# A change to a kernel

A Trainium2 kernel in Tile for eight cores. Each change is traced through the code before it is run; then its result is given, and at the end why.

## The inputs

From the reference program:

~~~python
D_MODEL = 1024
BATCH = 1
SEQ = 1024
DEPTH = 2
N_META = 16
N_MIXERS = 2
RMS_EPS = 1e-6
MLA_HEADS = 8
QK_NOPE = 128
QK_ROPE = 64
V_HEAD = 128
Q_LORA = 384
KV_LORA = 256
MLA_WIDTH = MLA_HEADS * V_HEAD
ROPE_BASE = 10000.0
Q_BLOCK = 128
MASK_VALUE = -1e30
LRU_WIDTH = 1024
LRU_BLOCKS = 4
LRU_BLOCK = LRU_WIDTH // LRU_BLOCKS
CONV_WIDTH = 4
LRU_C = 8.0
kernel_name = 'mla_rglru_interleaved_hybrid'
_drawn_inputs = setup_float32
def setup_float32(seed: int = 0) -> dict:
    key = jax.random.key(0)
    ks = jax.random.split(key, 24)
    n_a = (DEPTH + 1) // 2
    n_b = DEPTH // 2
    d = D_MODEL
    f32 = jnp.float32
    def nrm(k, shape, fan_in):
        return jax.random.normal(k, shape, f32) * (fan_in ** -0.5)
    def gain(k, shape):
        return 1.0 + 0.01 * jax.random.normal(k, shape, f32)
    a_in_cols = Q_LORA + KV_LORA + QK_ROPE + MLA_WIDTH
    u0 = jax.random.uniform(ks[17], (n_b, LRU_WIDTH), f32, minval=0.9, maxval=0.999)
    s0 = u0 ** (1.0 / LRU_C)
    lam = jnp.log(s0) - jnp.log1p(-s0)
    return {
        'x': jax.random.normal(ks[0], (BATCH, SEQ, d), f32),
        'meta_tokens': jax.random.normal(ks[1], (N_META, d), f32),
        'a_norm_g': gain(ks[2], (n_a, d)),
        'a_w_in': nrm(ks[3], (n_a, d, a_in_cols), d),
        'a_q_norm_g': gain(ks[4], (n_a, Q_LORA)),
        'a_kv_norm_g': gain(ks[5], (n_a, KV_LORA)),
        'a_w_uq': nrm(ks[6], (n_a, Q_LORA, MLA_HEADS * (QK_NOPE + QK_ROPE)), Q_LORA),
        'a_w_ukv': nrm(ks[7], (n_a, KV_LORA, MLA_HEADS * (QK_NOPE + V_HEAD)), KV_LORA),
        'a_w_out': nrm(ks[8], (n_a, MLA_WIDTH, d), MLA_WIDTH),
        'b_norm_g': gain(ks[9], (n_b, d)),
        'b_w_in': nrm(ks[10], (n_b, d, 2 * LRU_WIDTH), d),
        'b_conv_w': nrm(ks[11], (n_b, CONV_WIDTH, LRU_WIDTH), CONV_WIDTH),
        'b_conv_b': 0.01 * jax.random.normal(ks[12], (n_b, LRU_WIDTH), f32),
        'b_w_rg': nrm(ks[13], (n_b, LRU_BLOCKS, LRU_BLOCK, LRU_BLOCK), LRU_BLOCK),
        'b_b_rg': 0.01 * jax.random.normal(ks[14], (n_b, LRU_WIDTH), f32),
        'b_w_ig': nrm(ks[15], (n_b, LRU_BLOCKS, LRU_BLOCK, LRU_BLOCK), LRU_BLOCK),
        'b_b_ig': 0.01 * jax.random.normal(ks[16], (n_b, LRU_WIDTH), f32),
        'b_lam': lam,
        'b_w_out': nrm(ks[18], (n_b, LRU_WIDTH, d), LRU_WIDTH),
        'final_norm_g': gain(ks[19], (d,)),
    }
def setup_float32(seed=0):
    import zlib
    import numpy as np
    out = dict(_drawn_inputs(seed))
    spreads = {}
    factors = {'a_norm_g': 8.0,
     'a_q_norm_g': 8.0,
     'a_kv_norm_g': 8.0,
     'b_norm_g': 40.448,
     'b_b_rg': 64.0,
     'b_b_ig': 64.0,
     'final_norm_g': 181.113,
     'b_conv_b': 41.364}
    for name, (base, spread) in spreads.items():
        noise = np.random.default_rng([zlib.crc32(name.encode()), seed]).standard_normal(out[name].shape)
        drawn = base * np.exp(spread * noise) if base else spread * noise
        out[name] = __import__('jax').numpy.asarray(drawn.astype(out[name].dtype))
    for name, factor in factors.items():
        out[name] = (out[name] * factor).astype(out[name].dtype)
    return out
def setup_inputs():
    return {k: jnp.asarray(v).astype(jnp.bfloat16) for k, v in setup_float32(0).items()}
~~~

## The kernel

This version passes the check below.

~~~python
from contextlib import ExitStack
import numpy as np
from concourse import mybir, bass
from concourse.libnrt import PhysicalAddress, get_dma_mask_from_physical, logical_to_physical_core_id
BF = mybir.dt.bfloat16
F16 = mybir.dt.float16
F32 = mybir.dt.float32
ALU = mybir.AluOpType
AF = mybir.ActivationFunctionType
AX = mybir.AxisListType
G = [list(range(8))]
ALLAX = ("core_a", "core_b", "hbm")
W = 144
EPS = 1e-6
SC = 192.0 ** -0.5
def input_shard_spec():
    return {
        "a_w_uq": (None, None, ALLAX),
        "a_w_ukv": (None, None, ALLAX),
    }
def _rope_rows(pos):
    inv = 10000.0 ** (-np.arange(0, 64, 2, dtype=np.float64) / 64)
    ang = np.outer(inv, pos.astype(np.float64))
    c, s = np.cos(ang), np.sin(ang)
    cos = np.concatenate([c, c], 0)
    sin = np.concatenate([-s, s], 0)
    return cos, sin
def _consts():
    pc = np.zeros((8, 128, 330), np.float16)
    for r in range(8):
        cos, sin = _rope_rows(np.arange(128 * r, 128 * r + W))
        pc[r, :, 0:W] = np.concatenate([cos, cos], 0)
        pc[r, :, W:2 * W] = np.concatenate([sin, sin], 0)
        m = (np.arange(8) < r).astype(np.float32)
        ma = m.copy(); ma[0] = 0
        mb = 1 - m; mb[0] = 0
        pc[r, 0:16, 288:304] = np.eye(16) * float(r != 0)
        pc[r, 32:48, 288:304] = np.eye(16) * float(r == 0)
        pc[r, :, 304:312] = ma
        pc[r, :, 312:320] = mb
        pc[r, :, 320:328] = m
        pc[r, :, 328] = float(r == 0)
    cos, sin = _rope_rows(np.arange(1040))
    qt = np.concatenate([cos, sin], 0).astype(np.float16)
    ca = np.zeros((128, 400), np.float32)
    ca[:, 0:128] = np.eye(128)
    q, k = np.meshgrid(np.arange(128), np.arange(128), indexing="ij")
    ca[:, 128:256] = np.where(k <= q, 0, -1e30)
    ca[:, 256:384] = 1.0
    q, k = np.meshgrid(np.arange(128), np.arange(16), indexing="ij")
    ca[:, 384:400] = np.where((q < 112) | (k <= q - 112), 0, -1e30)
    return pc, qt, ca
def kernel(tc, ins, outs):
    nc = tc.nc
    out = outs[0]
    pcn, qtn, can = _consts()
    import ml_dtypes
    pc_d = nc.inline_tensor(pcn, "pc_tab")
    qt_d = nc.inline_tensor(qtn, "qt_tab")
    ca_d = nc.inline_tensor(can.astype(ml_dtypes.bfloat16), "ca_tab")
    V, S, P, T, D = nc.vector, nc.scalar, nc.gpsimd, nc.tensor, nc.sync
    with tc.sbuf_pool(name="sb", bufs=1) as sb, tc.sbuf_pool(name="wk", bufs=2) as wk, \
            tc.psum_pool(name="ps", bufs=1) as ps:
        def st(shape, dt, name):
            return sb.tile(shape, dt, name=name)
        paS = ExitStack()
        pa = paS.enter_context(tc.sbuf_pool(name="pa", bufs=1))
        def sA(shape, dt, name):
            return pa.tile(shape, dt, name=name)
        def sB(shape, dt, name):
            return pb_.tile(shape, dt, name=name)
        def psS():
            return ps.tile([128, 1024], F32, name="pS", tag="pS", bufs=3)
        def psX():
            return ps.tile([128, 512], F32, name="pX", tag="pX", bufs=1)
        def psT():
            return ps.tile([128, 1024], F16, name="pT", tag="pT", bufs=1)
        rot = [0]
        def psG():
            rot[0] += 1
            return psS() if rot[0] % 4 else psX()
        def behind(load, trig):
            tc.add_manual_dep(load.ins, trig.ins.name, SYNC, reason="bulk load behind the exchange")
        onr = st([128, W], F16, "onr")
        P.memset(onr[:], 1.0)
        wz = st([128, 512], BF, "wz")
        V.memset(wz[:], 0.0)
        def warm(n):
            pw = psX()
            for _ in range(n):
                T.matmul(pw[:], lhsT=wz[:, 0:128], rhs=wz[:], start=True, stop=True)
        warm(18)
        class Act:
            users, cur = [], None
            def __getattr__(self, n):
                return getattr(nc.scalar, n)
            def activation(self, out, in_, func, **k):
                r = nc.scalar.activation(out, in_, func, **k)
                if func in (AF.Ln, AF.Exp, AF.Tanh, AF.Sqrt):
                    tc.add_manual_dep(r.ins, Act.cur.ins.name, NOSYNC, reason="act table")
                    Act.users.append(r)
                return r
            def table(self, name):
                r = nc.scalar.preload_act_table_set(name)
                for u in Act.users:
                    tc.add_manual_dep(r.ins, u.ins.name, NOSYNC, reason="act table")
                Act.users, Act.cur = [], r
        S = Act()
        SYNC = mybir.DependencyInfo(mybir.DependencyClass.Sync, mybir.DependencyReason.DATA)
        NOSYNC = mybir.DependencyInfo(mybir.DependencyClass.NoSync, mybir.DependencyReason.DATA)
        epc = st([128, 8], F32, "epc")
        for i_, v_ in enumerate((1024 * EPS, 384 * EPS, 256 * EPS, float(np.log(32.0)), EPS)):
            V.memset(epc[:, i_:i_ + 1], v_)
        def rsqrt(dst, src, e, b=None):
            S.activation(dst, src, AF.Ln, bias=epc[:, e:e + 1])
            if b is None:
                S.activation(dst, dst, AF.Exp, scale=-0.5)
            else:
                S.activation(dst, dst, AF.Exp, scale=-0.5, bias=epc[:, b:b + 1])
        pid = nc.sync.partition_id()
        xs = st([128, 1024], BF, "xs")
        xh = st([128, 1024], BF, "xh")
        V.memset(xh[:], 0.0)
        wina = sA([128, 8, 1728], BF, "wina")
        wina_v = ins["a_w_in"].rearrange("o (k p) n -> p (o k) n", p=128)
        S.dma_start(out=xh[32:48, :], in_=ins["meta_tokens"][:, :])
        S.dma_start(out=wina[:, 0:4, 384:704], in_=wina_v[:, 0:4, 384:704])
        x = ins["x"]
        D.dma_start(out=xs[:], in_=x[0, bass.ds(pid * 128, 128), :])
        pc = st([128, 330], F16, "pc")
        D.dma_start(out=xh[0:16, :], in_=x[0, bass.ds((pid * 128 + 1008) % 1024, 16), :])
        ca = st([128, 400], BF, "ca")
        prm = sA([128, 128], BF, "prm")
        prm2 = sA([128, 128], BF, "prm2")
        P.memset(prm[:], 0.0)
        P.memset(prm2[:], 0.0)
        brow = st([128, 2048], BF, "brow")
        rows = {}
        def prow(tile, eng, ti, names):
            off = 0
            for nm, n in names:
                src = ins[nm]
                if nm == "b_conv_w":
                    src = src.rearrange("o j (k p) -> (o j k) p", p=128)
                else:
                    src = src.rearrange("o (k p) -> (o k) p", p=128)
                eng.dma_start(out=tile[off:off + n, :], in_=src)
                rows[nm] = (ti, off, n)
                off += n
        prow(prm, P, 0, [("a_norm_g", 8), ("a_q_norm_g", 3), ("a_kv_norm_g", 2)])
        S.dma_start(out=ca[:], in_=ca_d[:, :])
        S.table("natural_log_exp_and_others")
        D.dma_start(out=pc[:], in_=pc_d[bass.ds(pid, 1), :, :].rearrange("o p c -> p (o c)"))
        prow(prm2, P, 1, [("b_norm_g", 8), ("b_conv_w", 32), ("b_conv_b", 8), ("b_lam", 8)])
        P.memset(brow[:], 0.0)
        P.dma_start(out=brow[0:1, 0:1024], in_=ins["b_b_rg"][:, :])
        P.dma_start(out=brow[0:1, 1024:2048], in_=ins["b_b_ig"][:, :])
        D.dma_start(out=wina[:, 4:8, 384:704], in_=wina_v[:, 4:8, 384:704])
        D.dma_start(out=wina[:, :, 0:384], in_=wina_v[:, :, 0:384])
        wukv = sA([128, 2, 256], BF, "wukv")
        D.dma_start(out=wukv[:], in_=ins["a_w_ukv"].rearrange("o (k p) n -> p (o k) n", p=128))
        wuq = sA([128, 3, 256], BF, "wuq")
        D.dma_start(out=wuq[:, :, 0:192], in_=ins["a_w_uq"].rearrange("o (k p) n -> p (o k) n", p=128))
        qt = sA([128, 1040], F16, "qt")
        D.dma_start(out=qt[:], in_=qt_d[:, :])
        D.dma_start(out=wina[:, :, 704:1472], in_=wina_v[:, :, 704:1472])
        wouta = st([128, 8, 1024], BF, "wouta")
        winb = st([128, 8, 2048], BF, "winb")
        winb_v = ins["b_w_in"].rearrange("o (k p) n -> p (o k) n", p=128)
        wrg = st([128, 8, 256], BF, "wrg")
        wig = st([128, 8, 256], BF, "wig")
        identb = ca[:, 0:128]
        ones = ca[:, 256:384]
        id16 = st([128, 128], F16, "id16")
        V.tensor_copy(id16[:], identb)
        is0 = st([128, 1], F32, "is0")
        V.tensor_copy(is0[:], pc[:, 328:329])
        pps = psG()
        T.matmul(pps[:, 0:128], lhsT=prm[:], rhs=identb, start=True, stop=True)
        prmT = st([128, 128], F32, "prmT")
        V.tensor_copy(prmT[:, 0:16], pps[:, 0:16])
        prmT2 = st([128, 128], F32, "prmT2")
        def pcol(nm):
            t, o, n = rows[nm]
            return (prmT, prmT2)[t][:, o:o + n]
        gqs = st([128, 5], F32, "gqs")
        V.tensor_scalar(gqs[:, 0:3], pcol("a_q_norm_g"), float(384 ** 0.5), None, ALU.mult)
        V.tensor_scalar(gqs[:, 3:5], pcol("a_kv_norm_g"), float(256 ** 0.5), None, ALU.mult)
        wkr = sA([128, 8, 256], BF, "wkr")
        P.tensor_copy(wkr[:, :, 0:64], wina[:, :, 640:704])
        V.tensor_copy(wkr[:, :, 64:128], wina[:, :, 640:704])
        for o, e_ in ((128, V), (192, P)):
            e_.tensor_copy(wkr[:, :, o:o + 32], wina[:, :, 672:704])
            e_.tensor_copy(wkr[:, :, o + 32:o + 64], wina[:, :, 640:672])
        junk = st([128, 1024], BF, "junk")
        junk2 = sA([128, 1024], BF, "junk2")
        ss = st([128, 4], F32, "ss")
        xn = sA([128, 1024], F16, "xn")
        xnh = sA([128, 1024], F16, "xnh")
        S.activation(junk[:], xs[:], AF.Square, accum_out=ss[:, 0:1])
        rsqrt(ss[:, 2:3], ss[:, 0:1], 0, 3)
        V.tensor_scalar(xn[:], xs[:], ss[:, 2:3], None, ALU.mult)
        ssh = st([128, 2], F32, "ssh")
        V.scalar_tensor_tensor(junk2[:, 0:512], xh[:, 0:512], 1.0, xh[:, 0:512], ALU.mult, ALU.mult, accum_out=ssh[:, 0:1])
        S.activation(junk2[:, 512:1024], xh[:, 512:1024], AF.Square, accum_out=ssh[:, 1:2])
        V.tensor_tensor(ss[:, 1:2], ssh[:, 0:1], ssh[:, 1:2], ALU.add)
        rsqrt(ss[:, 3:4], ss[:, 1:2], 0, 3)
        V.tensor_scalar(xnh[:], xh[:], ss[:, 3:4], None, ALU.mult)
        hnT = sA([128, 8, W], F16, "hnT")
        ga = pcol("a_norm_g")
        def groups(n):
            k = 0
            while k < n:
                yield k, min(3, n - k)
                k += 3
        def gview(pt, n):
            return pt[:, 0:n * W].rearrange("p (k t) -> p k t", t=W)
        for k0, n in groups(8):
            pt = psG()
            for i in range(n):
                k = k0 + i
                T.matmul(pt[:, i * W + 16:(i + 1) * W], lhsT=xn[:, k * 128:(k + 1) * 128], rhs=id16[:], start=True, stop=True)
                T.matmul(pt[:, i * W:i * W + 16], lhsT=xnh[:, k * 128:(k + 1) * 128], rhs=pc[:, 288:304], start=True, stop=True)
            V.tensor_tensor(hnT[:, k0:k0 + n, :], gview(pt, n), ga[:, k0:k0 + n].unsqueeze(2).to_broadcast([128, n, W]), ALU.mult)
        lat = sA([128, 6, W], F16, "lat")
        def latent(cols, w, nt):
            pt = psG()
            for i in range(nt):
                for k in range(8):
                    T.matmul(pt[:, i * W:(i + 1) * W], lhsT=w[:, k, cols + i * 128:cols + (i + 1) * 128], rhs=hnT[:, k, :],
                             start=(k == 0), stop=(k == 7))
            return pt
        def latnorm(pt, n, dst, gcol, dim):
            sq = wk.tile([128, 3, W], BF, name="sq")
            S.activation(sq[:, 0:n, :], gview(pt, n), AF.Square)
            pb = psX()
            for i in range(n):
                T.matmul(pb[:, 0:W], lhsT=ones, rhs=sq[:, i, :], start=(i == 0), stop=(i == n - 1))
            rs = wk.tile([128, W], F32, name="rs")
            rsqrt(rs[:], pb[:, 0:W], {384: 1, 256: 2}[dim])
            for i in range(n):
                V.scalar_tensor_tensor(lat[:, dst + i, :], pt[:, i * W:(i + 1) * W], gqs[:, gcol + i:gcol + i + 1], rs[:], ALU.mult, ALU.mult)
        latk = lat[:, 3:6, :].rearrange("p k t -> p (k t)")
        latq = lat[:, 0:3, :].rearrange("p k t -> p (k t)")
        gatk = sA([128, 8, 3 * W], F16, "gatk")
        gatq = sA([128, 8, 3 * W], F16, "gatq")
        ALLG = dict(replica_groups=G, shared_outs=[gatk[:], gatq[:]], sems=2)
        pkv = latent(384, wina, 2)
        pkr = latent(0, wkr, 2)
        latnorm(pkv, 2, 3, 3, 256)
        kt1 = sA([128, W], F32, "kt1")
        kt2 = sA([128, W], F32, "kt2")
        V.tensor_tensor(kt1[:], pkr[:, 0:W], pc[:, 0:W], ALU.mult)
        V.tensor_tensor(kt2[:], pkr[:, W:2 * W], pc[:, W:2 * W], ALU.mult)
        V.tensor_tensor(lat[:, 5, :], kt1[:], kt2[:], ALU.add)
        with tc.collective(**ALLG) as cc:
            nk = cc.remote_dma_broadcast_einops(gatk[:], latk, remote_sem=cc.sems[0], repeat="R p f -> S p R f")
            pq = latent(0, wina, 3)
            latnorm(pq, 3, 0, 0, 384)
            nq = cc.remote_dma_broadcast_einops(gatq[:], latq, remote_sem=cc.sems[1], repeat="R p f -> S p R f")
            cc.wait_inc(cc.sems[0], nk, acquire=[gatk[:]])
            cc.wait_inc(cc.sems[1], nq, acquire=[gatq[:]])
        tq = cc.triggers[-1]
        behind(D.dma_start(out=wina[:, :, 1472:1728], in_=wina_v[:, :, 1472:1728]), tq)
        behind(D.dma_start(out=wouta[:], in_=ins["a_w_out"].rearrange("o (k p) n -> p (o k) n", p=128)), tq)
        behind(D.dma_start(out=winb[:, :, 0:1024], in_=winb_v[:, :, 0:1024]), tq)
        behind(D.dma_start(out=wrg[:], in_=ins["b_w_rg"].rearrange("o g (kk p) j -> p (o g kk) j", p=128)), tq)
        behind(D.dma_start(out=wig[:], in_=ins["b_w_ig"].rearrange("o g (kk p) j -> p (o g kk) j", p=128)), tq)
        V.tensor_copy(wuq[:, :, 192:224], wuq[:, :, 160:192])
        V.tensor_copy(wuq[:, :, 224:256], wuq[:, :, 128:160])
        pps2 = psG()
        T.matmul(pps2[:, 0:128], lhsT=prm2[:], rhs=identb, start=True, stop=True)
        V.tensor_copy(prmT2[:], pps2[:, 0:128])
        gb32 = st([128, 8], F32, "gb32")
        V.tensor_scalar(gb32[:], pcol("b_norm_g"), 32.0, None, ALU.mult)
        convd = st([128, 32, 128], BF, "convd")
        cw = pcol("b_conv_w")
        for j in range(4):
            P.tensor_tensor(convd[:, 8 * j:8 * j + 8, :], identb.unsqueeze(1).to_broadcast([128, 8, 128]),
                            cw[:, 8 * j:8 * j + 8].unsqueeze(2).to_broadcast([128, 8, 128]), ALU.mult)
        S.table("exp_and_others")
        gsil = sA([128, 8, W], F16, "gsil")
        def gate(k0, n):
            pt = psG()
            for i in range(n):
                for k in range(8):
                    c = 704 + (k0 + i) * 128
                    T.matmul(pt[:, i * W:(i + 1) * W], lhsT=wina[:, k, c:c + 128], rhs=hnT[:, k, :], start=(k == 0), stop=(k == 7))
            th = wk.tile([128, 3, W], F32, name="th")
            S.activation(th[:, 0:n, :], gview(pt, n), AF.Tanh, scale=0.5)
            V.tensor_scalar(th[:, 0:n, :], th[:, 0:n, :], 0.5, 0.5, ALU.mult, ALU.add)
            V.tensor_tensor(gsil[:, k0:k0 + n, :], gview(pt, n), th[:, 0:n, :], ALU.mult)
        gate(0, 3)
        gate(3, 3)
        gk = gatk[:].rearrange("p r (k t) -> p r k t", t=W)
        gq = gatq[:].rearrange("p r (k t) -> p r k t", t=W)
        qn = sA([128, 1152], F16, "qn")
        qr = sA([128, 1152], F16, "qr")
        kn = sA([128, 1040], F16, "kn")
        kr = sA([128, 1040], F16, "kr")
        P.memset(qn[:, 0:112], 0.0)
        P.memset(qr[:, 0:112], 0.0)
        vv = sA([128, 9, 129], F16, "vv")
        P.memset(vv[:, :, 128:129], 1.0)
        prob = [sA([128, 1152], F16, f"prob{i}") for i in range(4)]
        for p_ in prob:
            P.memset(p_[:, 0:112], 0.0)
        gm = sA([128, 2, 128], F16, "gm")
        P.memset(gm[:], 0.0)
        orh = sA([128, 8, 128], F16, "orh")
        P.memset(orh[:], 0.0)
        V.tensor_copy(gm[:, :, 112:128], gk[:, 0, 0:2, 0:16])
        V.tensor_copy(kr[:, 0:16], gk[:, 0, 2, 0:16])
        V.tensor_copy(kr[:, 16:1040].rearrange("p (r t) -> p r t", t=128), gk[:, :, 2, 16:W])
        for c in range(2):
            pt = psG()
            for i in range(2):
                T.matmul(pt[:, 0:512], lhsT=wukv[:, i, 0:128], rhs=gk[:, 4 * c:4 * c + 4, i, 16:W], start=(i == 0), stop=(i == 1))
            S.copy(kn[:, 16 + 512 * c:16 + 512 * c + 512], pt[:, 0:512])
        for c in range(3):
            pt = psG()
            bl = range(1 + 4 * c, min(9, 5 + 4 * c)) if c < 2 else [0]
            for n_, b in enumerate(bl):
                for i in range(2):
                    l = gm[:, i, :] if b == 0 else gk[:, b - 1, i, 16:W]
                    T.matmul(pt[:, n_ * 128:(n_ + 1) * 128], lhsT=l, rhs=wukv[:, i, 128:256], start=(i == 0), stop=(i == 1))
            nb = len(bl)
            V.tensor_copy(vv[:, bl[0]:bl[0] + nb, 0:128], pt[:, 0:nb * 128].rearrange("p (b d) -> p b d", d=128))
        pm = psG()
        for i in range(2):
            T.matmul(pm[:, 0:16], lhsT=wukv[:, i, 0:128], rhs=gk[:, 0, i, 0:16], start=(i == 0), stop=(i == 1))
        S.copy(kn[:, 0:16], pm[:, 0:16])
        def qproj(c):
            pt = psG()
            for i in range(3):
                T.matmul(pt[:, 0:512], lhsT=wuq[:, i, 0:128], rhs=gq[:, 4 * c:4 * c + 4, i, 16:W], start=(i == 0), stop=(i == 2))
            S.copy(qn[:, 128 + 512 * c:128 + 512 * c + 512], pt[:, 0:512])
            pt = psG()
            for i in range(3):
                T.matmul(pt[:, 0:512], lhsT=wuq[:, i, 128:256], rhs=gq[:, 4 * c:4 * c + 4, i, 16:W], start=(i == 0), stop=(i == 2))
            V.tensor_tensor(qr[:, 128 + 512 * c:128 + 512 * c + 512], pt[:, 0:512], qt[:, 16 + 512 * c:16 + 512 * c + 512], ALU.mult)
        ob = sA([128, 9, 128], F16, "ob")
        order = [8, 7, 6, 5, 4, 3, 2, 1, 0]
        mxs = {}
        def scores(t):
            i = order[t]
            K = 16 + 128 * i
            pr = prob[t % 4]
            sS = psS()
            ql_ = qn[:, 128 * i:128 * i + 128]
            qr_ = qr[:, 128 * i:128 * i + 128]
            d0 = K - 128 if i else 0
            mx = wk.tile([128, 8], F32, name="mx", bufs=5)
            mxs[t] = mx
            chunks = ([(0, 16, psX()[:, 0:16])] if K > 1024 else [])
            o = 16 if chunks else 0
            for a in range(o, K, 512):
                b = min(a + 512, K)
                chunks.append((a, b, sS[:, a - o:b - o]))
            for ci, (a, b, sv) in enumerate(chunks):
                m0, m1 = max(a, d0), min(b, K)
                hasm = m1 > m0
                T.matmul(sv, lhsT=ql_, rhs=kn[:, a:b], start=True, stop=False)
                T.matmul(sv, lhsT=qr_, rhs=kr[:, a:b], start=False, stop=not hasm)
                if hasm:
                    mk = ca[:, 128 + m0 - d0:128 + m1 - d0] if i else ca[:, 384:400]
                    T.matmul(sv[:, m0 - a:m1 - a], lhsT=identb, rhs=mk, start=False, stop=True)
            n = len(chunks)
            for ci, (a, b, sv) in enumerate(chunks):
                V.tensor_reduce(mx[:, ci:ci + 1], sv, AX.X, ALU.max)
            if n == 3:
                V.tensor_tensor(mx[:, 0:1], mx[:, 0:1], mx[:, 1:2], ALU.max)
            if n == 1:
                V.tensor_scalar(mx[:, 4:5], mx[:, 0:1], -SC, None, ALU.mult)
            else:
                V.tensor_scalar(mx[:, 4:5], mx[:, 0:1], mx[:, n - 1:n], -SC, ALU.max, ALU.mult)
            S.activation(pr[:, 112 + o:112 + K], sS[:, 0:K - o], AF.Exp, bias=mx[:, 4:5], scale=SC)
            if o:
                S.activation(pr[:, 112:128], chunks[0][2], AF.Exp, bias=mx[:, 4:5], scale=SC)
        def transp(t):
            i = order[t]
            pr = prob[t % 4]
            pts = wk.tile([128, 1152], F16, name="pts", bufs=3)
            for c0, c1 in ((0, min(8, i + 1)), (8, i + 1)):
                if c1 <= c0:
                    continue
                pT = psT()
                for b in range(c0, c1):
                    T.transpose(pT[:, (b - c0) * 128:(b - c0 + 1) * 128], pr[:, b * 128:(b + 1) * 128], id16[:])
                h = (c0 + c1 + 1) // 2 if c1 - c0 > 3 else c1
                for b0, b1 in ((c0, h), (h, c1)):
                    if b1 > b0:
                        V.tensor_copy(pts[:, b0 * 128:b1 * 128], pT[:, (b0 - c0) * 128:(b1 - c0) * 128])
            return pts
        def pv(t, pts):
            i = order[t]
            mx = mxs[t]
            po = psX()
            for b in range(i + 1):
                T.matmul(po[:, 0:129], lhsT=pts[:, b * 128:(b + 1) * 128], rhs=vv[:, b, :], start=(b == 0), stop=(b == i))
            V.reciprocal(mx[:, 5:6], po[:, 128:129])
            if i > 2:
                S.activation(ob[:, i, :], po[:, 0:128], AF.Copy, scale=mx[:, 5:6])
            else:
                V.tensor_scalar(ob[:, i, :], po[:, 0:128], mx[:, 5:6], None, ALU.mult)
        def steps(ts):
            for t in ts:
                pts = transp(t)
                if t + 3 < 9:
                    scores(t + 3)
                pv(t, pts)
        with tc.manual_schedule(engines={mybir.EngineType.PE, mybir.EngineType.DVE, mybir.EngineType.Activation}):
            qproj(1)
            scores(0)
            qproj(0)
            pm = psX()
            for i in range(3):
                T.matmul(pm[:, 16:32], lhsT=wuq[:, i, 0:128], rhs=gq[:, 0, i, 0:16], start=(i == 0), stop=(i == 2))
            for i in range(3):
                T.matmul(pm[:, 32:48], lhsT=wuq[:, i, 128:256], rhs=gq[:, 0, i, 0:16], start=(i == 0), stop=(i == 2))
            S.copy(qn[:, 112:128], pm[:, 16:32])
            V.tensor_tensor(qr[:, 112:128], pm[:, 32:48], qt[:, 0:16], ALU.mult)
            scores(1)
            scores(2)
            steps(range(9))
        orx = sA([128, 8, 128], F16, "orx")
        with tc.collective(replica_groups=G, shared_outs=[orx[:], orh[96:128]], sems=1) as cc:
            n1 = cc.remote_dma_broadcast_einops(orx[:], ob[:, 1:9, :], remote_sem=cc.sems[0], rearrange="R p S f -> S p R f")
            n2 = cc.remote_dma_broadcast_einops(orh[96:128], ob[96:128, 0:8, :], remote_sem=cc.sems[0], rearrange="R p S f -> S p R f")
            cc.wait_inc(cc.sems[0], n1 + n2, acquire=[orx[:], orh[96:128]])
        behind(D.dma_start(out=winb[:, :, 1024:2048], in_=winb_v[:, :, 1024:2048]), cc.triggers[-1])
        gate(6, 2)
        S.table("natural_log_exp_and_others")
        yT = sA([128, 8, W], F16, "yT")
        for k0, n in groups(8):
            pt = psG()
            for i in range(n):
                k = k0 + i
                T.matmul(pt[:, i * W + 16:(i + 1) * W], lhsT=orx[:, k, :], rhs=id16[:], start=True, stop=True)
                T.matmul(pt[:, i * W:i * W + 16], lhsT=orh[:, k, :], rhs=id16[:, 112:128], start=True, stop=True)
            V.tensor_tensor(yT[:, k0:k0 + n, :], gview(pt, n), gsil[:, k0:k0 + n, :], ALU.mult)
        hg = st([128, 8, W], BF, "hg")
        h1b = st([128, 8, 128], BF, "h1b")
        sq1 = sA([128, 8, W], BF, "sq1")
        for k0, n in groups(8):
            pt = psG()
            for i in range(n):
                k = k0 + i
                o = slice(i * W, (i + 1) * W)
                for r in range(8):
                    T.matmul(pt[:, o], lhsT=wouta[:, r, k * 128:(k + 1) * 128], rhs=yT[:, r, :], start=(r == 0), stop=False)
                T.matmul(pt[:, i * W + 16:(i + 1) * W], lhsT=xs[:, k * 128:(k + 1) * 128], rhs=identb, start=False, stop=False)
                T.matmul(pt[:, i * W:i * W + 16], lhsT=xh[:, k * 128:(k + 1) * 128], rhs=pc[:, 288:304], start=False, stop=True)
            pv = gview(pt, n)
            V.tensor_tensor(hg[:, k0:k0 + n, :], pv, gb32[:, k0:k0 + n].unsqueeze(2).to_broadcast([128, n, W]), ALU.mult)
            S.activation(sq1[:, k0:k0 + n, :], pv, AF.Square)
            S.copy(h1b[:, k0:k0 + n, :], pv[:, :, 16:W])
        lam = pcol("b_lam")
        l1 = st([128, 8], F32, "l1")
        l2 = st([128, 8], F32, "l2")
        l3 = st([128, 8], F32, "l3")
        l4 = st([128, 8], F32, "l4")
        sp2 = st([128, 8], F32, "sp2")
        V.scalar_tensor_tensor(l1[:], lam, -1.0, lam, ALU.mult, ALU.min)
        S.activation(l1[:], l1[:], AF.Exp)
        V.tensor_scalar(l2[:], l1[:], 1.0, None, ALU.add)
        S.activation(l3[:], l2[:], AF.Ln)
        V.tensor_scalar(l4[:], l2[:], 1.0, None, ALU.is_equal)
        V.tensor_tensor(l3[:], l3[:], l4[:], ALU.add)
        V.scalar_tensor_tensor(l2[:], l2[:], 1.0, l4[:], ALU.subtract, ALU.add)
        V.reciprocal(l2[:], l2[:])
        V.tensor_tensor(l3[:], l3[:], l2[:], ALU.mult)
        V.tensor_tensor(l3[:], l3[:], l1[:], ALU.mult)
        V.tensor_scalar(l4[:], lam, -1.0, 0.0, ALU.mult, ALU.max)
        V.tensor_tensor(l3[:], l3[:], l4[:], ALU.add)
        V.tensor_scalar(sp2[:], l3[:], 4.0, None, ALU.mult)
        pb = psX()
        for k in range(8):
            T.matmul(pb[:, 0:W], lhsT=ones, rhs=sq1[:, k, :], start=(k == 0), stop=(k == 7))
        rs1 = st([128, W], F32, "rs1")
        rsqrt(rs1[:], pb[:, 0:W], 0)
        S.table("exp_and_others")
        paS.close()
        paS = ExitStack()
        pb_ = paS.enter_context(tc.sbuf_pool(name="pb", bufs=1, reuse_waits="tile"))
        woutb = sB([128, 8, 1024], BF, "woutb")
        gfin = sB([128, 1024], BF, "gfin")
        D.dma_start(out=woutb[:], in_=ins["b_w_out"].rearrange("o (k p) n -> p (o k) n", p=128))
        D.dma_start(out=gfin[:], in_=ins["final_norm_g"][:].partition_broadcast(128))
        up = sB([128, 8, 3 + W], F16, "up")
        P.memset(up[:, :, 0:3], 0.0)
        zer = sB([128, 128], F32, "zer")
        P.memset(zer[:], 0.0)
        gs2 = sB([128, 8, 128], BF, "gs2")
        og = sB([128, 8, 1024], BF, "og")
        P.memset(og[:], 0.0)
        def rsb(n):
            return rs1[:].unsqueeze(1).to_broadcast([128, n, W])
        def ugroup(k0, n):
            pt = psG()
            for i in range(n):
                for k in range(8):
                    c = (k0 + i) * 128
                    T.matmul(pt[:, i * W:(i + 1) * W], lhsT=winb[:, k, c:c + 128], rhs=hg[:, k, :], start=(k == 0), stop=(k == 7))
            V.tensor_tensor(up[:, k0:k0 + n, 3:3 + W], gview(pt, n), rsb(n), ALU.mult)
        def ggroup(h):
            pt = psG()
            for i in range(4):
                for k in range(8):
                    c = 1024 + (4 * h + i) * 128
                    T.matmul(pt[:, i * 128:(i + 1) * 128], lhsT=winb[:, k, c:c + 128], rhs=hg[:, k, 16:W], start=(k == 0), stop=(k == 7))
            gz = wk.tile([128, 4, 128], F32, name="gz")
            V.scalar_tensor_tensor(gz[:], pt[:, 0:512].rearrange("p (k t) -> p k t", t=128), 0.5,
                                   rs1[:, 16:W].unsqueeze(1).to_broadcast([128, 4, 128]), ALU.mult, ALU.mult)
            th = wk.tile([128, 4, 128], F32, name="thg")
            S.activation(th[:], gz[:], AF.Tanh)
            V.scalar_tensor_tensor(gs2[:, 4 * h:4 * h + 4, :], th[:], 1.0, gz[:], ALU.add, ALU.mult)
        for k0, n in groups(8):
            ugroup(k0, n)
        ggroup(0)
        uc = sB([128, 8, W], F16, "uc")
        cb = pcol("b_conv_b")
        for k0, n in groups(8):
            pt = psG()
            for i in range(n):
                k = k0 + i
                for j in range(4):
                    T.matmul(pt[:, i * W:(i + 1) * W], lhsT=convd[:, 8 * j + k, :], rhs=up[:, k, j:j + W], start=(j == 0), stop=(j == 3))
            V.tensor_tensor(uc[:, k0:k0 + n, :], gview(pt, n), cb[:, k0:k0 + n].unsqueeze(2).to_broadcast([128, n, W]), ALU.add)
        zz = sB([128, 8, W], F32, "zz")
        aa = sB([128, 8, W], F32, "aa")
        thi = sB([128, 8, W], F16, "thi")
        tt = sB([128, 8, W], F32, "tt")
        bb = sB([128, 8, W], F32, "bb")
        sr = sB([128, 8], F32, "sr")
        def gates(w, off, k0, n):
            pt = psG()
            for i in range(n):
                m = k0 + i
                g_ = m // 2
                for kk in range(2):
                    T.matmul(pt[:, i * W:(i + 1) * W], lhsT=w[:, 2 * g_ + kk, (m % 2) * 128:(m % 2) * 128 + 128], rhs=uc[:, 2 * g_ + kk, :],
                             start=(kk == 0), stop=False)
                T.matmul(pt[:, i * W:(i + 1) * W], lhsT=brow[:, off + m * 128:off + (m + 1) * 128], rhs=onr[:], start=False, stop=True)
            return pt
        for k0, n in groups(8):
            pt = gates(wrg, 0, k0, n)
            thr = wk.tile([128, 3, W], F32, name="thr")
            S.activation(thr[:, 0:n, :], gview(pt, n), AF.Tanh, scale=0.5)
            V.scalar_tensor_tensor(zz[:, k0:k0 + n, :], thr[:, 0:n, :], 1.0, sp2[:, k0:k0 + n].unsqueeze(2).to_broadcast([128, n, W]), ALU.add, ALU.mult)
            S.activation(tt[:, k0:k0 + n, :], zz[:, k0:k0 + n, :], AF.Tanh, scale=0.5)
            S.activation(aa[:, k0:k0 + n, :], zz[:, k0:k0 + n, :], AF.Exp, scale=-1.0)
        ggroup(1)
        for k0, n in groups(8):
            pt = gates(wig, 1024, k0, n)
            S.activation(thi[:, k0:k0 + n, :], gview(pt, n), AF.Tanh, scale=0.5)
            V.scalar_tensor_tensor(bb[:, k0:k0 + n, :], thi[:, k0:k0 + n, :], 1.0, uc[:, k0:k0 + n, :], ALU.add, ALU.mult)
        V.tensor_reduce(sr[:], zz[:, :, 16:W], AX.X, ALU.add)
        stat = sB([128, 16], F32, "stat")
        S.activation(stat[:, 0:8], sr[:], AF.Exp, scale=-1.0)
        S.table("sqrt_and_others")
        hh = sB([128, 8, W], F32, "hh")
        cu = sB([128, 8, 128], F32, "cu")
        for k0, n in groups(8):
            kk = slice(k0, k0 + n)
            sq_ = wk.tile([128, 3, W], F32, name="sqt")
            S.activation(sq_[:, 0:n, :], tt[:, kk, :], AF.Sqrt, scale=0.25)
            V.scalar_tensor_tensor(sq_[:, 0:n, :], aa[:, kk, :], 1.0, sq_[:, 0:n, :], ALU.add, ALU.mult)
            P.memset(sq_[:, 0:n, 0:1], 0.5)
            P.tensor_scalar(sq_[:, 0:n, 0:16], sq_[:, 0:n, 0:16], is0[:, 0:1], None, ALU.mult)
            V.tensor_tensor(bb[:, kk, :], bb[:, kk, :], sq_[:, 0:n, :], ALU.mult)
            for m in range(k0, k0 + n):
                V.tensor_tensor_scan(hh[:, m, :], aa[:, m, :], bb[:, m, :], 0.0, ALU.mult, ALU.add)
        V.tensor_copy(stat[:, 8:16], hh[:, :, W - 1:W].rearrange("p m o -> p (m o)"))
        gst = sB([128, 8, 16], F32, "gst")
        with tc.collective(replica_groups=G, shared_outs=[gst[:]], sems=1) as cc:
            n = cc.remote_dma_broadcast_einops(gst[:], stat[:], remote_sem=cc.sems[0], repeat="R p f -> S p R f")
            cc.wait_inc(cc.sems[0], n, acquire=[gst[:]])
        for m in range(8):
            V.tensor_tensor_scan(cu[:, m, :], aa[:, m, 16:W], zer[:], 1.0, ALU.mult, ALU.add)
        gA = gst[:, :, 0:8].rearrange("p r m -> p m r")
        gH = gst[:, :, 8:16].rearrange("p r m -> p m r")
        a2 = sB([128, 8, 8], F32, "a2")
        h2 = sB([128, 8, 8], F32, "h2")
        v64 = lambda o: pc[:, o:o + 8].unsqueeze(1).to_broadcast([128, 8, 8])
        V.tensor_tensor(a2[:], gA, v64(304), ALU.mult)
        V.tensor_tensor(a2[:], a2[:], v64(312), ALU.add)
        V.tensor_tensor(h2[:], gH, v64(320), ALU.mult)
        cs = sB([128, 8, 8], F32, "cs")
        V.tensor_tensor_scan(cs[:].rearrange("p m r -> p (m r)"), a2[:].rearrange("p m r -> p (m r)"),
                             h2[:].rearrange("p m r -> p (m r)"), 0.0, ALU.mult, ALU.add)
        y2 = sB([128, 8, 128], BF, "y2")
        po = psS()
        for k in range(8):
            T.matmul(po[:, k * 128:(k + 1) * 128], lhsT=h1b[:, k, :], rhs=identb, start=(k % 4 == 0), stop=False, skip_group_check=True)
        for m in range(8):
            V.scalar_tensor_tensor(cu[:, m, :], cu[:, m, :], cs[:, m, 7:8], hh[:, m, 16:W], ALU.mult, ALU.add)
            V.tensor_tensor(y2[:, m, :], cu[:, m, :], gs2[:, m, :], ALU.mult)
            for c in range(2):
                T.matmul(po[:, c * 512:(c + 1) * 512], lhsT=y2[:, m, :], rhs=woutb[:, m, c * 512:(c + 1) * 512], start=False, stop=(m == 7), skip_group_check=True)
        ss2 = sB([128, 2], F32, "ss2")
        pg = sB([128, 1024], F32, "pg")
        S.activation(junk[:], po[:], AF.Square, accum_out=ss2[:, 0:1])
        V.tensor_tensor(pg[:], po[:], gfin[:], ALU.mult)
        S.activation(ss2[:, 1:2], ss2[:, 0:1], AF.Sqrt, scale=1.0 / 1024, bias=epc[:, 4:5])
        V.reciprocal(ss2[:, 1:2], ss2[:, 1:2])
        ow = sB([128, 1024], BF, "ow")
        V.tensor_scalar(ow[:], pg[:], ss2[:, 1:2], None, ALU.mult)
        outr = out[0].rearrange("(r p) f -> p r f", p=128)
        with tc.collective(replica_groups=G, shared_outs=[og[:]], sems=2) as cc:
            for arm in tc.SwitchCoreId([mybir.EngineType.Pool], n=256):
                lg = arm.logical
                rk = lg % 8
                ph = logical_to_physical_core_id(lg - lg % 8, arm.node_id_4, trn_type="TRN2")
                dst = PhysicalAddress.from_phys(ph)
                mask = get_dma_mask_from_physical(arm.pa.phys, ph)
                cc.remote_dma(og[:, rk, :], ow[:], remote_sem=cc.sems[rk // 4], pid=dst.pnc, routing_id=arm.pa.rid, dma_engine_mask=mask)
                if rk == 0:
                    for h in range(2):
                        total = 0
                        for q in range(4 * h, 4 * h + 4):
                            pq_ = logical_to_physical_core_id(lg - lg % 8 + q, arm.node_id_4, trn_type="TRN2")
                            total += bin(get_dma_mask_from_physical(pq_, ph)).count("1")
                        cc.wait_inc(cc.sems[h], total, acquire=[og[:, 4 * h:4 * h + 4, :]])
        D.dma_start(out=outr[:, 0:4], in_=og[:, 0:4])
        S.dma_start(out=outr[:, 4:8], in_=og[:, 4:8])
        paS.close()
~~~

## The check

Each version is built for the chip and then run in the instruction-level simulator with its race detector on. The run must end, and the outputs must be finite and agree with the reference within bounds. A version can fail by a data race, a semaphore race, a deadlock, NaN or inf, wrong values, a read of memory that it has not written, or a refusal by the build. The simulator fills memory that was never written with NaN and refuses most reads of bytes that still belong to an earlier tile. Tile gives a tile its slot at its first write; tiles of one tag take their slots in the order in which the code first writes them, while other ready work may be reordered; a deadlock over slots is found when the kernel is built.

## Change 1, to the kernel above

~~~diff
--- before.py
+++ after.py
@@ -163,7 +163,8 @@
         D.dma_start(out=wuq[:, :, 0:192], in_=ins["a_w_uq"].rearrange("o (k p) n -> p (o k) n", p=128))
         qt = sA([128, 1040], F16, "qt")
         D.dma_start(out=qt[:], in_=qt_d[:, :])
-        D.dma_start(out=wina[:, :, 704:1472], in_=wina_v[:, :, 704:1472])
+        D.dma_start(out=wina[:, :, 704:1088], in_=wina_v[:, :, 704:1088])
+        D.dma_start(out=wina[:, :, 1088:1472], in_=wina_v[:, :, 1088:1472])
         wouta = st([128, 8, 1024], BF, "wouta")
         winb = st([128, 8, 2048], BF, "winb")
         winb_v = ins["b_w_in"].rearrange("o (k p) n -> p (o k) n", p=128)
@@ -280,8 +281,8 @@
                             cw[:, 8 * j:8 * j + 8].unsqueeze(2).to_broadcast([128, 8, 128]), ALU.mult)
         S.table("exp_and_others")
         gsil = sA([128, 8, W], F16, "gsil")
-        def gate(k0, n):
-            pt = psG()
+        def gate(k0, n, pt=None):
+            pt = psG() if pt is None else pt
             for i in range(n):
                 for k in range(8):
                     c = 704 + (k0 + i) * 128
@@ -342,7 +343,8 @@
         ob = sA([128, 9, 128], F16, "ob")
         order = [8, 7, 6, 5, 4, 3, 2, 1, 0]
         mxs = {}
-        def scores(t):
+        exps = {}
+        def smm(t):
             i = order[t]
             K = 16 + 128 * i
             pr = prob[t % 4]
@@ -374,9 +376,10 @@
                 V.tensor_scalar(mx[:, 4:5], mx[:, 0:1], -SC, None, ALU.mult)
             else:
                 V.tensor_scalar(mx[:, 4:5], mx[:, 0:1], mx[:, n - 1:n], -SC, ALU.max, ALU.mult)
-            S.activation(pr[:, 112 + o:112 + K], sS[:, 0:K - o], AF.Exp, bias=mx[:, 4:5], scale=SC)
-            if o:
-                S.activation(pr[:, 112:128], chunks[0][2], AF.Exp, bias=mx[:, 4:5], scale=SC)
+            exps[t] = [(pr[:, 112 + o:112 + K], sS[:, 0:K - o])] + ([(pr[:, 112:128], chunks[0][2])] if o else [])
+        def sexp(t):
+            for dst, src in exps[t]:
+                S.activation(dst, src, AF.Exp, bias=mxs[t][:, 4:5], scale=SC)
         def transp(t):
             i = order[t]
             pr = prob[t % 4]
@@ -388,9 +391,9 @@
                 for b in range(c0, c1):
                     T.transpose(pT[:, (b - c0) * 128:(b - c0 + 1) * 128], pr[:, b * 128:(b + 1) * 128], id16[:])
                 h = (c0 + c1 + 1) // 2 if c1 - c0 > 3 else c1
-                for b0, b1 in ((c0, h), (h, c1)):
+                for b0, b1, e_ in ((c0, h, V.tensor_copy), (h, c1, S.copy if i > 3 else V.tensor_copy)):
                     if b1 > b0:
-                        V.tensor_copy(pts[:, b0 * 128:b1 * 128], pT[:, (b0 - c0) * 128:(b1 - c0) * 128])
+                        e_(pts[:, b0 * 128:b1 * 128], pT[:, (b0 - c0) * 128:(b1 - c0) * 128])
             return pts
         def pv(t, pts):
             i = order[t]
@@ -400,18 +403,22 @@
                 T.matmul(po[:, 0:129], lhsT=pts[:, b * 128:(b + 1) * 128], rhs=vv[:, b, :], start=(b == 0), stop=(b == i))
             V.reciprocal(mx[:, 5:6], po[:, 128:129])
             if i > 2:
-                S.activation(ob[:, i, :], po[:, 0:128], AF.Copy, scale=mx[:, 5:6])
-            else:
-                V.tensor_scalar(ob[:, i, :], po[:, 0:128], mx[:, 5:6], None, ALU.mult)
-        def steps(ts):
-            for t in ts:
+                return S.activation(ob[:, i, :], po[:, 0:128], AF.Copy, scale=mx[:, 5:6])
+            return V.tensor_scalar(ob[:, i, :], po[:, 0:128], mx[:, 5:6], None, ALU.mult)
+        def steps():
+            prev = None
+            for t in range(9):
                 pts = transp(t)
+                if prev is not None:
+                    pv(t - 1, prev)
                 if t + 3 < 9:
-                    scores(t + 3)
-                pv(t, pts)
+                    smm(t + 3)
+                    sexp(t + 3)
+                prev = pts
+            return pv(8, prev)
         with tc.manual_schedule(engines={mybir.EngineType.PE, mybir.EngineType.DVE, mybir.EngineType.Activation}):
             qproj(1)
-            scores(0)
+            smm(0)
             qproj(0)
             pm = psX()
             for i in range(3):
@@ -420,16 +427,19 @@
                 T.matmul(pm[:, 32:48], lhsT=wuq[:, i, 128:256], rhs=gq[:, 0, i, 0:16], start=(i == 0), stop=(i == 2))
             S.copy(qn[:, 112:128], pm[:, 16:32])
             V.tensor_tensor(qr[:, 112:128], pm[:, 32:48], qt[:, 0:16], ALU.mult)
-            scores(1)
-            scores(2)
-            steps(range(9))
+            sexp(0)
+            smm(1)
+            sexp(1)
+            smm(2)
+            sexp(2)
+            gate(6, 2, psX())
+            last = steps()
         orx = sA([128, 8, 128], F16, "orx")
         with tc.collective(replica_groups=G, shared_outs=[orx[:], orh[96:128]], sems=1) as cc:
             n1 = cc.remote_dma_broadcast_einops(orx[:], ob[:, 1:9, :], remote_sem=cc.sems[0], rearrange="R p S f -> S p R f")
             n2 = cc.remote_dma_broadcast_einops(orh[96:128], ob[96:128, 0:8, :], remote_sem=cc.sems[0], rearrange="R p S f -> S p R f")
             cc.wait_inc(cc.sems[0], n1 + n2, acquire=[orx[:], orh[96:128]])
         behind(D.dma_start(out=winb[:, :, 1024:2048], in_=winb_v[:, :, 1024:2048]), cc.triggers[-1])
-        gate(6, 2)
         S.table("natural_log_exp_and_others")
         yT = sA([128, 8, W], F16, "yT")
         for k0, n in groups(8):
@@ -461,7 +471,8 @@
         l3 = st([128, 8], F32, "l3")
         l4 = st([128, 8], F32, "l4")
         sp2 = st([128, 8], F32, "sp2")
-        V.scalar_tensor_tensor(l1[:], lam, -1.0, lam, ALU.mult, ALU.min)
+        sp0 = V.scalar_tensor_tensor(l1[:], lam, -1.0, lam, ALU.mult, ALU.min)
+        tc.add_manual_dep(sp0.ins, last.ins.name, NOSYNC, reason="after the attention")
         S.activation(l1[:], l1[:], AF.Exp)
         V.tensor_scalar(l2[:], l1[:], 1.0, None, ALU.add)
         S.activation(l3[:], l2[:], AF.Ln)
~~~

### Trace

**1. The diff, hunk by hunk.**
- The `wina` load of 704:1472 becomes two loads, 704:1088 and 1088:1472.
- `gate` takes an optional PSUM tile `pt`.
- `scores` becomes `smm` (matmuls, max, negated bias) and `sexp` (the exponentials). `exps[t]` carries the access patterns between them: `pr`, `sS` and the `pX` chunk.
- `transp` sends the second half-copy to `S.copy` when i > 3.
- `pv` returns its last instruction. `steps` runs `pv` one trip late.
- The manual block's order becomes `qproj(1)`, `smm(0)`, `qproj(0)`, `pm`, `sexp(0)`, `smm(1)`, `sexp(1)`, `smm(2)`, `sexp(2)`, `gate(6, 2, psX())`, `steps()`.
- `gate(6, 2)` leaves its place after the output exchange.
- `sp0` gets a NoSync edge from `last`.

**2. The split load.** 704 + 3·128 = 1088, so `gate(0, 3)` reads 704:1088 and `gate(3, 3)` reads 1088:1472. The two loads join exactly, and 1472:1728 still comes from the load behind `tq`. All the bytes are written.

**3. PSUM budget.** `pS` is [128,1024] F32, 4 KiB, two banks, three buffers: six banks. `pX` is one bank with `bufs=1`, and `pT` is 1024 × 2 bytes, one bank. That makes the eight banks the Trainium skill's PSUM page gives per partition. `pX` has a single slot, so every `pX` tile must be released before the next one's first write.

**4. Which tiles sit in `pX` around the block?** `psG` gives `psX()` whenever `rot[0] % 4 == 0`. Counting the calls in code order:
- `pps` is 1, and the three `hnT` groups are 2, 3, 4.
- `pkv` is 5, `pkr` 6, `pq` 7, `pps2` 8.
- The two early gates are 9 and 10.
- The `kn` chunks are 11 and 12, the `vv` chunks 13, 14, 15, and `pm` for `kn` is 16.
- `qproj(1)` takes 17 and 18, both `pS`.
- `qproj(0)` takes 19 (`pS`) and 20, and 20 % 4 = 0, so its second tile is a `pX` tile.

`smm(0)` lies between 18 and 19. There i = 8 and K = 16 + 1024 = 1040, so `chunks = ([(0, 16, psX()[:, 0:16])] if K > 1024 else [])` takes a `pX` tile, and its matmuls come first in the chunk loop. The `pX` order is therefore: call 16, the `smm(0)` chunk, `qproj(0)`'s second tile, `pm`.

**5. Who is the last reader of the `smm(0)` chunk?** Before the change, the exponential `S.activation(pr[:, 112:128], chunks[0][2], AF.Exp, ...)` stood inside `scores(0)`, ahead of `qproj(0)`. Now o = 16, so `exps[0]` gets `[(pr[:, 112:128], chunks[0][2])]`, and the read happens in `sexp(0)`. In the code `sexp(0)` follows `qproj(0)`, the `pm` matmuls and `S.copy(qn[:, 112:128], pm[:, 16:32])`. A tile is released only when all its accessors are done, so this slot stays held until the second activation of `sexp(0)`.

**6. Can `sexp(0)` run before the next `pX` writer needs the slot?** The block is `tc.manual_schedule(engines={... PE, ... DVE, ... Activation})`, which names all three engines, so the order written is taken as each engine's order.
- PE: `smm(0)` matmuls, the first half of `qproj(0)` (a `pS` tile), then the second half of `qproj(0)`, whose first matmul needs the `pX` slot, then the `pm` matmuls.
- ACT: `S.copy(qn[:, 128:640])` from tile 19, then `S.copy(qn[:, 112:128], pm[:, 16:32])`, then the two activations of `sexp(0)`.

PE's matmul for tile 20 waits for the release of the `smm(0)` chunk, so for `sexp(0)`. `sexp(0)` stands on ACT behind the copy from `pm`. That copy waits for the `pm` matmuls, which stand on PE behind tile 20. The Trainium skill's PSUM page calls the ScalarE queue strict FIFO and says matmuls start and complete in program order, so the emitted order offers no way round. The cycle is closed. Even if tile 20 had been a `pS` tile, the `pm` matmuls would need the same `pX` slot, and the same cycle would remain through `pm` alone.

**7. Could another order break the cycle?** `sexp(0)` has no data dependence on `pm`; it needs only `mx`, `sS` and the chunk. A scheduler free to move ACT work could place it before the copy. The only obstacle is the manual order, whose implementation is not printed; its engine set includes Activation, and that is the natural reading of the call.

**8. `pS` in the same stretch.** First writes run 17, 18, `smm(0)`, 19, `smm(1)`, `smm(2)`. With three slots, `smm(1)` can reuse 18's and `smm(2)` comes after `sexp(0)`. This tag adds no second cycle.

**9. `steps`.** For t = 0: `transp(0)`, `smm(3)`, `sexp(3)`. `prob[3]` is fresh there. For t = 1: `transp(1)`, `pv(0)`, then `smm(4)` and `sexp(4)` into `prob[0]`, already transposed. `mx` has five buffers: `smm(5)` at t = 2 follows `pv(1)`, so tile 0 is free. `pts` has three buffers and two live. At t = 5 `smm(8)` is the last; at t = 8 `pv(7)` runs and then `pv(8)`. From t = 1 on K ≤ 912, so no score takes `pX`.

**10. The rest.** `gate(6, 2, psX())` uses 2·144 = 288 of 512 columns, and its Tanh belongs to the `exp_and_others` set, active there. `S.copy` from `pT` reads F16 PSUM, which the PSUM page allows ScalarE at element alignment. i = 0 in the last `pv`, so `last` is the DVE `tensor_scalar`, ahead of `sp0` in code; the edge points forward.

**11. Weighing.** One fault stands: the `pX` slot cycle between PE and ACT, certain under the written engine order and met when slots are assigned at build time. The places after it close. The forecast is a deadlock over the single `pX` slot, with the remaining doubt on whether the manual order binds ACT.

Verdict before the run: it deadlocks (chance of passing: 5 in 100).

### Result

The version deadlocked.

~~~text
concourse.bass_interp.DeadlockException: Deadlock detected!
Tile pX_502 (needed by I-503, InstMatmult from kernel.py::341) is waiting for a slot of tag 'pX' (without tag= or offset=, a tile's tag is its name) of pool 'ps' (bufs=1); all of that tag's slots are held by pX_484.
If the tiles on a line above must be live at the same time, raise bufs= for their tag or give some of them another tag.
Core 0, ins I-504, InstMatmult from kernel.py::341 deadlocked waiting for instruction I-503, InstMatmult from kernel.py::341 to start in instruction I-504
Core 0, ins I-505, InstMatmult from kernel.py::341 deadlocked waiting for instruction I-504, InstMatmult from kernel.py::341 to start in instruction I-505
Core 0, ins I-506, InstTensorTensor from kernel.py::342 deadlocked waiting for instruction I-505, InstMatmult from kernel.py::341 to complete in instruction I-506
Core 0, ins I-508, InstMatmult from kernel.py::425 deadlocked waiting for instruction I-503, InstMatmult from kernel.py::341 to start in instruction I-508
Core 0, ins I-508, InstMatmult from kernel.py::425 deadlocked waiting for instruction I-505, InstMatmult from kernel.py::341 to start in instruction I-508
Core 0, ins I-509, InstMatmult from kernel.py::425 deadlocked waiting for instruction I-508, InstMatmult from kernel.py::425 to start in instruction I-509
Core 0, ins I-510, InstMatmult from kernel.py::425 deadlocked waiting for instruction I-509, InstMatmult from kernel.py::425 to start in instruction I-510
Core 0, ins I-511, InstMatmult from kernel.py::427 deadlocked waiting for instruction I-510, InstMatmult from kernels/ti
~~~

## Trying a fix

Step 6 found it: `pX_502`, first written by I-503, is `qproj(0)`'s second tile; `pX_484` is the `smm(0)` chunk, and the stuck I-508 is the first `pm` matmul. The chunk's last read must precede ACT's copy from `pm`; `sexp(0)` directly after `smm(0)` supplies that.

~~~diff
--- before.py
+++ after.py
@@ -420,4 +420,5 @@
             qproj(1)
             smm(0)
+            sexp(0)
             qproj(0)
             pm = psX()
@@ -428,5 +429,4 @@
             S.copy(qn[:, 112:128], pm[:, 16:32])
             V.tensor_tensor(qr[:, 112:128], pm[:, 32:48], qt[:, 0:16], ALU.mult)
-            sexp(0)
             smm(1)
             sexp(1)
~~~

`sexp(0)` now needs only `smm(0)`'s matmuls and maxima, so the chunk is released before PE's second `qproj(0)` tile. Later `pX` users in the block are `pm`, the gate and each `pv`, all read before the next. `smm(8)` is step 5's last `pS` writer. Dropping one `psG` call shifts the rotation: the first output group moves into `pX` with 432 of 512 columns, which fits. A race hidden by the deadlock is the remaining doubt. Chance of passing: 90 in 100.

The patched version passed the check.

The pass confirms that reading the chunk before `qproj(0)` cures the fault; the patched version was not run on a chip. The patch gives up the placing of `sexp(0)` behind `qproj(0)` and the `pm` copy, so every `sexp` again directly follows its `smm`. Moving forward only the exponential that reads `chunks[0][2]` would also release the slot in time; no run tried that.

## Why change 1 failed

The deciding rule is that a `bufs=1` tag gives its slot to the next tile only after the earlier one lets go, and a tile lets go after its last access. The message names the waiting tile and the holder of the slot.

The passing kernel has the same `psX()` chunk, but there the exponential closes `scores(0)`, before `qproj(0)`, so the slot was free when the next `pX` tile was first written.

On a chip. The build stops while the instructions are being ordered, so no program exists and nothing reaches a chip.

The trace in hindsight. Steps 4 to 6 decided it: the count of twenty `psG()` calls, the late reader in `sexp(0)`, and the ring through the `pm` copy. Recounted, the `pX` order call 16, chunk, call 20, `pm` stands. Step 7 rested on how the manual order binds Activation, which is not printed; the deadlock fits that reading, and so does the pass once `sexp(0)` is written earlier. Step 6's remark that `pm` alone would close the cycle is not run. The patched version's pass covers, for the check, the delayed `pv`, `S.copy` out of `pT`, the moved `gate(6, 2, psX())` and the edge from `last`, all together and none of them alone. The trace named no second fault, and none showed.

To carry over. When the last read of a tile in a `bufs=1` tag is moved later in a manually ordered block, list every tile of that tag first written in between and check whether the moved read stands behind work that needs one of them.
